# A change to a kernel

A Trainium2 kernel in raw Bass. Each change is traced through the code before it is run; then its result is given, and at the end why.

## The inputs

From the reference program:

~~~python
D_MODEL = 1024
BATCH = 1
SEQ = 512
DEPTH = 1
DEC_BATCH = 8
DEC_SEQ = 1
PAST_LEN = 256
PAGE_SIZE = 128
BRANCH_W = 512
CONV_W = BRANCH_W
CONV_K = 3
SB_HEADS = 8
SB_HEAD_DIM = 64
SB_W = SB_HEADS * SB_HEAD_DIM
SB_BIAS_INIT = -6.0
X_HEADS = 4
X_HEAD_DIM = 128
X_W = X_HEADS * X_HEAD_DIM
N_MEM = 256
N_BRANCH = 3
Q_BLOCK = 128
N_GROUPS = 4
EXPERTS_PER_GROUP = 8
N_EXPERTS = N_GROUPS * EXPERTS_PER_GROUP
TOP_K = 2
D_EXPERT = 512
MOE_BLOCK = 128
EPS = 1e-6
SPLIT_SIZES = (CONV_W, CONV_W, CONV_W, SB_W, SB_W, SB_W, X_W, N_BRANCH * D_MODEL)
SPLIT_POINTS = tuple(int(i) for i in np.cumsum(SPLIT_SIZES)[:-1])
D_IN = sum(SPLIT_SIZES)
kernel_name = 'hybrid_conv_stickbreak_memxattn_hmoe_step'
~~~

The reference program's inputs, by name, type and shape:

~~~text
x_prompt: float32 [1, 512, 1024]
x_sample: float32 [8, 1, 1024]
mem_prompt: float32 [1, 256, 1024]
cache_k: float32 [20, 128, 8, 64]
cache_v: float32 [20, 128, 8, 64]
cache_mem_k: float32 [8, 256, 4, 128]
cache_mem_v: float32 [8, 256, 4, 128]
state_conv: float32 [8, 2, 512]
page_table: int32 [8, 2]
norm1: float32 [1024]
w_in: float32 [1024, 6656]
conv_w: float32 [3, 512]
sb_bias: float32 [8]
mem_norm: float32 [1024]
w_mem_kv: float32 [1024, 1024]
q_norm: float32 [128]
k_norm: float32 [128]
w_branch: float32 [3, 512, 1024]
w_o: float32 [1024, 1024]
norm2: float32 [1024]
w_group: float32 [1024, 4]
b_group: float32 [4]
w_router: float32 [1024, 32]
b_router: float32 [32]
w1: float32 [32, 1024, 512]
w3: float32 [32, 1024, 512]
w2: float32 [32, 512, 1024]
~~~

## The kernel

This version passes the check below. Parts that the changes do not touch are left out, as marked.

~~~python
from contextlib import ExitStack
import concourse.bass as bass
from concourse import mybir
F32 = mybir.dt.float32
F32R = mybir.dt.float32r
I32 = mybir.dt.int32
ALU = mybir.AluOpType
ACT = mybir.ActivationFunctionType
AX = mybir.AxisListType
P = 128
D = 1024
SEQ = 512
NB = 8
TOK = SEQ + NB
NT = SEQ // P + 1
HALF_TOK = TOK // 2
KD = D // P
W = 512
CW = W // P
# ... lines 20 to 28 left out
DE = 512
# ... lines 30 to 33 left out
IN_CHUNKS = 28
RING = 4
U0, C0, B0, X0, V0, K0, Q0 = (CW * i for i in range(7))
PART1, FIRST = 4 * CW, 3 * CW
BRANCH_ORDER = (0, 2, 1)
YS_AT = (U0, B0, C0)
KEY_RING = 3
COLS = 32
WS, OUTS_KEPT = 3, 4
PER = P // COLS
CAP = 64
EXTRA = (2 * TOK) // CAP
BLOCKS = NE + EXTRA
SLOTS = BLOCKS * CAP
# ... lines 48 to 50 left out
def build(nc, io):
    ctx = ExitStack()
    with ctx:
# ... lines 54 to 70 left out
        def sem(name):
            return ctx.enter_context(nc.semaphore(name))
# ... lines 73 to 113 left out
        state = place("state", "x", 10240, [2 * W])
# ... lines 115 to 129 left out
        proj = place("proj", "ys", 0, [IN_CHUNKS, TOK])
# ... lines 131 to 135 left out
        w_mem = place("w_mem", "t", 29056, [KD, D])
# ... lines 137 to 152 left out
        y_hi_conv = [place(f"y_hi_conv{c}", region, at_chunk * chunk, [TOK], F32R) for c, (region, at_chunk) in enumerate(
            (("ys", C0 + 2), ("ys", C0 + 3), ("qk", V0 - FIRST + 2), ("qk", V0 - FIRST + 3)))]
        y_hi_x = place("y_hi_x", "ys", U0 * chunk, [CW, TOK], F32R)
        y_hi_sb = place("y_hi_sb", "ys", B0 * chunk, [CW, TOK], F32R)
        y_hi = (y_hi_conv, [y_hi_x[:, c, :] for c in range(CW)], [y_hi_sb[:, c, :] for c in range(CW)])
        w_br_hi = [place("w_br_hi_conv", "ys", (B0 + 3) * chunk, [CW, P], F32R),
# ... lines 159 to 161 left out
        prob_t = place("prob_t", "qk", (V0 - FIRST) * chunk, [2, SEQ])
        a_sb = place("a_sb", "qk", 0, [2, SCORE_N])
        w1_sb = [place("w1_a", "t", 0, [KD, DE]), place("w1_b", "ws", 16384, [KD, DE]), place("w1_c", "xn", 0, [KD, DE])]
        w3_sb = [place("w3_a", "t", 16384, [KD, DE]), place("w3_b", "qk", 0, [KD, DE]), place("w3_c", "ys", 0, [KD, DE])]
# ... lines 166 to 169 left out
        xg = [place(f"xg_{j}", "t", 44160 + 4096 * j, [D]) for j in range(WS)]
        xg_t = place("xg_t", "t", 56448, [2, KD, CAP])
        y_out = place("y_out", "ys", 16384, [OUTS_KEPT, DE])
        up_sb = place("up_sb", "t", 36992, [2, DE])
        gate_h = place("gate_h", "t", 41088, [CW, CAP])
        act_t = place("act_t", "t", 42112, [2, CW, CAP])
# ... lines 176 to 205 left out
        limits = route("limits", [TOK // CAP])
        over_part = route("over_part", [NE, TOK // CAP])
# ... lines 208 to 211 left out
        pos_at = place("pos_at", "t", 52576, [CAP])
# ... lines 213 to 224 left out
        steps = misc("steps", [EXTRA])
        tok_f = misc("tok_f", [NT])
        over_who = place("over_who", "t", 32768, [EXTRA, NE])
# ... lines 228 to 231 left out
        at_pos = place("at_pos", "t", 36992, [2 * NT, CAP])
        in_block = place("in_block", "t", 39552, [2 * NT, BLOCKS])
        over_cnt = misc("over_cnt", [EXTRA])
        over_i = misc("over_i", [EXTRA + 1], I32)
        slot_tok = misc("slot_tok", [BLOCKS], I32)
        slot_now = misc("slot_now", [WS], I32)
# ... lines 238 to 240 left out
        y_dram = nc.dram_tensor("y_dram", [SLOTS, D], F32, kind="Internal").ap()
        acc_all = ctx.enter_context(nc.psum_tensor("acc_all", [P, 8 * 512], F32))
        def bank(b, n=1):
            return acc_all[:, b * 512:(b + n) * 512]
        def acc_pair(b):
            return bank(b, 2).rearrange("p (a n) -> p a n", a=2)[:, :, 0:HALF_TOK]
        def halves(tile):
            return tile.rearrange("p (a n) -> p a n", a=2)
        def rows(tt):
            return P if tt < NT - 1 else NB
# ... lines 251 to 258 stand in the diff
        MS_MEM, MS_QX, MS_MK, MS_H = NT + 1, NT + 2, NT + 3, NT + 4
        xt_ps, xt_hi, xt_lo, xst_ps, xst_f = (sem(n) for n in ("xt_ps", "xt_hi", "xt_lo", "xst_ps", "xst_f"))
# ... lines 261 to 268 stand in the diff
        val_ld, mval_ld, val_used = [sem("val_ld0"), sem("val_ld1")], [sem("mval_ld0"), sem("mval_ld1")], sem("val_used")
        bq_ps, bq_used, dot_ok = sem("bq_ps"), sem("bq_used"), sem("dot_ok")
        cs_ps, cs_mx, cs_exp, cs_nrm, ct_ps, ct_sb, cy_ps, cy_sb = (sem(n) for n in (
            "cs_ps", "cs_mx", "cs_exp", "cs_nrm", "ct_ps", "ct_sb", "cy_ps", "cy_sb"))
        z_ps, z_read, ln_ok, sp_ok, sp_cut, s_ps, t_ok, t_cut, a_ok, y_ps, y_sb = (sem(n) for n in (
            "z_ps", "z_read", "ln_ok", "sp_ok", "sp_cut", "s_ps", "t_ok", "t_cut", "a_ok", "y_ps", "y_sb"))
        zs_ok, zsln_ok, zssp_ok, ss_ps, ts_ok, as_ok = (sem(n) for n in (
            "zs_ok", "zsln_ok", "zssp_ok", "ss_ps", "ts_ok", "as_ok"))
        zm_ps, zm_mx, pm_exp, pm_ok, pmt_ps, pmt_sb = (sem(n) for n in (
            "zm_ps", "zm_mx", "pm_exp", "pm_ok", "pmt_ps", "pmt_sb"))
        yg_sb, yt_ps, yt_sb = (sem(n) for n in ("yg_sb", "yt_ps", "yt_sb"))
# ... lines 280 to 288 stand in the diff
        h_ok, ht_ps, ht_sb, h_st = (sem(n) for n in ("h_ok", "ht_ps", "ht_sb", "h_st"))
# ... lines 290 to 296 stand in the diff
        ydr_st, ys_ld, y_done = [sem(f"ydr_st{j}") for j in range(OUTS_KEPT)], [sem(f"ys_ld{t}") for t in range(NT)], sem("y_done")
        (JOB_QSS, JOB_MT, JOB_V, JOB_STATE, JOB_MP, JOB_Q, JOB_QX, JOB_K, JOB_U, JOB_MK, JOBS) = (
            0, 1, 5, 10, 11, 15, 16, 17, 22, 23, 25)
        START_TILES = (NT - 1, 0, 1, 2, 3)
        def cols(b, first, n):
            return acc_all[:, b * 512 + first:b * 512 + first + n]
        MERGE_TILES = (0, NT - 1, 1, 2, 3)
        ZM_AT, PMT_AT, SUMS_AT = 0, 256, 0
# ... lines 305 to 312 left out
        def _(sp):
            for t in START_TILES:
                if t == NT - 1:
                    sp.dma_start(x_in[0:NB, t, :], io["x_sample"].rearrange("b s d -> (b s) d")).then_inc(x_ld[t], 16)
                else:
                    sp.dma_start(x_in[:, t, :], io["x_prompt"].rearrange("b s d -> (b s) d")[tok(t), :]).then_inc(x_ld[t], 16)
            sp.dma_start(norm1_t[:, :], io["norm1"]).then_inc(norm_ld, 16)
            for j in range(2):
                sp.dma_start(w_raw[:, j, :, :], io["w_in"][j]).then_inc(w_ld[j], 16)
            for tile, name in ((mnorm_t, "mem_norm"), (qnorm_t, "q_norm")):
                sp.dma_start(tile[:, :], io[name]).then_inc(small_ld, 16)
            for j in range(2, RING):
                sp.dma_start(w_raw[:, j, :, :], io["w_in"][j]).then_inc(w_ld[j], 16)
            sp.dma_start(mem_in[:, :, :], io["mem_prompt"].rearrange("b (t p) d -> p (b t) d", p=P)).then_inc(mem_ld, 16)
            sp.dma_start(conv_t[:, :, :], io["conv_w"]).then_inc(small_ld, 16)
            sp.dma_start(sbias_bc[:, :], io["sb_bias"].partition_broadcast(P)).then_inc(small_ld, 16)
            sp.dma_start(knorm_bc[:, :], io["k_norm"].partition_broadcast(P)).then_inc(small_ld, 16)
            sp.dma_start(rbias_bc[:, :], io["router_b"].partition_broadcast(P)).then_inc(small_ld, 16)
            def load_chunk(m):
                sp.wait_ge(w_used, m - RING + 1)
# ... lines 333 to 349 stand in the diff
                load_chunk(m + RING)
                if m == 20:
                    sp.wait_ge(tp_sb, JOB_V + NT)
                    for tt in range(NT - 1):
                        sp.dma_start(io["v_p"][tok(tt), :], v_tok[:, tt, :]).then_inc(mid_st, 16)
                    sp.dma_start(io["v_s"], v_s[0:NB, :]).then_inc(mid_st, 16)
                if m == 24:
                    sp.wait_ge(tp_sb, JOB_MP + 4)
                    sp.dma_start(io["mem_v"].rearrange("(t p) c -> p t c", p=P), mv[:, :, :]).then_inc(mid_st, 16)
                    for n in range(RING):
                        load_branch(n)
                if m == 25:
                    sp.wait_ge(mk_ok, 1)
                    sp.dma_start(io["mem_k"].rearrange("(t p) c -> p t c", p=P), mk[:, :, :]).then_inc(mid_st, 16)
                    sp.dma_start(io["conv_s"][:, 0, :], state[0:NB, W:2 * W]).then_inc(mid_st, 16)
            for tt in range(NT):
# ... lines 366 to 368 left out
                else:
                    sp.dma_start(io["k_s"], k_s[0:NB, :]).then_inc(mid_st, 16)
            sp.wait_ge(tp_sb, JOB_U + 1)
            sp.dma_start(io["conv_p"], conv_out[0:2, :]).then_inc(mid_st, 16)
            sp.dma_start(io["conv_s"][:, 1, :], conv_out[2:2 + NB, :]).then_inc(mid_st, 16)
            w1_d = io["w1"].rearrange("e (p k) n -> e p k n", p=P)
            w3_d = io["w3"].rearrange("e (p k) n -> e p k n", p=P)
# ... lines 376 to 381 left out
            sp.wait_ge(y_sb, HEADS)
            sp.wait_ge(yt_sb, 4)
            sp.dma_start(w_o[:, :, :], io["w_o"].rearrange("(k p) n -> p k n", p=P)).then_inc(wo_ld, 16)
            sp.dma_start(x1[:, 0:NT - 1, :], io["x_prompt"].rearrange("b (t p) d -> p (b t) d", p=P)).then_inc(x1_ld, 16)
            sp.dma_start(x1[0:NB, NT - 1, :], io["x_sample"].rearrange("b s d -> (b s) d")).then_inc(x1_ld, 16)
            for j in range(RING):
                n = 2 * KD + j
                sp.wait_ge(mg_ok, n + 3)
# ... lines 390 to 414 stand in the diff
                for j in range(WS):
                    load_expert(WS * i + WS + j, j, WS * i + j + 1)
            for e in range(NE // WS * WS, NE):
                load_expert(e, e % WS, e - WS + 1)
            sp.wait_ge(over_ok, 1)
            n_extra = sp.value_load(over_i[0:1, EXTRA:EXTRA + 1], min_val=0, max_val=EXTRA)
            with sp.If(n_extra > 0):
                with sp.Fori(0, EXTRA) as i:
# ... lines 423 to 434 stand in the diff
                    sp.dma_start(io["y_s"], x1[0:NB, tt, :]).then_inc(out_st, 16)
            sp.wait_ge(out_st, 16 * NT)
            for j in range(2):
                sp.wait_ge(kout_st[j], 32)
        @block.gpsimd
        def _(pool):
            steps_done = [0]
            def link(ins):
# ... lines 443 to 457 left out
            pool.dma_start(page_i[:, :], io["page_table"].rearrange("b j -> (b j)").partition_broadcast(P)).then_inc(page_ld, 16)
# ... lines 459 to 503 left out
            pool.iota(steps[:, :], pattern=[[1, EXTRA]], base=0, channel_multiplier=0,
                      allow_small_or_imprecise_dtypes=True).then_inc(pool_step, 1)
            pool.iota(first_slot[:, :], pattern=[[CAP, NE]], base=0, channel_multiplier=0,
# ... lines 507 to 509 left out
            pool.iota(limits[:, :], pattern=[[CAP, TOK // CAP]], base=CAP, channel_multiplier=0,
                      allow_small_or_imprecise_dtypes=True).then_inc(pool_step, 1)
            pool.iota(block_at[:, :], pattern=[[CAP, BLOCKS + 1]], base=0, channel_multiplier=0,
                      allow_small_or_imprecise_dtypes=True).then_inc(pool_step, 1)
            pool.iota(pos_at[:, :], pattern=[[1, CAP]], base=-CAP, channel_multiplier=0,
# ... lines 515 to 525 left out
            def gather(slot, block):
                pool.tensor_copy(slot_now[0:CAP, slot:slot + 1], slot_tok[0:CAP, bass.ds(block, 1)]).then_inc(now_ok, 1)
                pool.wait_ge(now_ok, block + 1)
                pool.sem_inc(carried_pool, 1)
                pool.indirect_dma_start(
                    out=xg[slot][0:CAP, :], out_offset=None, in_=h_dram,
                    in_offset=bass.IndirectOffsetOnAxis(ap=slot_now[0:CAP, slot:slot + 1], axis=0)).then_inc(xg_ld[slot], 16)
            for j in range(WS):
                gather(j, j)
            with pool.Fori(0, NE // WS - 1) as i:
                for j in range(WS):
                    pool.wait_ge(xgt_ps, WS * i + j + 1)
                    gather(j, WS * i + j + WS)
# ... lines 539 to 556 stand in the diff
                    in_offset=bass.IndirectOffsetOnAxis(ap=d[0:rows(tt), tt:tt + 1], axis=0)).then_inc(ys_ld[tt], 16)
        @block.tensor
        def _(pe):
            def turn(out, in_, k):
                return pe.transpose(out, in_, ident[0:k, 0:k])
            pe.wait_ge(consts, 5)
            pe.wait_ge(xn_ok, 1)
            for k in range(KD):
                mm = turn(cols(2, 384 + k * NB, NB), x_in[0:NB, NT - 1, k * P:(k + 1) * P], NB)
# ... lines 566 to 608 left out
            def turn_tokens(n, first, tt):
                out = job_bank(n)
                for c in range(CW):
                    mm = turn(out[0:rows(tt), c * P:(c + 1) * P], proj[:, first + c, tok(tt)], P)
# ... lines 613 to 620 left out
            def project_memory(q):
                mt, half = divmod(q, 2)
                out = job_bank(JOB_MP + q)
                for k in range(KD):
                    mm = pe.matmul(out, mem_t[:, k, mt * P:(mt + 1) * P], w_mem[:, k, half * W:(half + 1) * W],
                                   start=(k == 0), stop=(k == KD - 1))
                mm.then_inc(tp_ps, 1)
            for m in range(PART1, IN_CHUNKS):
                project(m, m % RING)
                if m == 16:
                    pe.wait_ge(qxsq_ok, 1)
                    out = job_bank(JOB_QSS)
                    for tt in range(NT):
                        for h in range(XH):
                            mm = pe.matmul(out[0:rows(tt), tt * XH + h:tt * XH + h + 1], qx_sq[:, h, tok(tt)],
                                           ones[:, 0:1], start=True, stop=True)
                    mm.then_inc(tp_ps, 1)
                    pe.wait_ge(xn_ok, NT + 2)
                elif m in (17, 18):
                    turn_memory(2 * (m - 17))
                    turn_memory(2 * (m - 17) + 1)
# ... lines 642 to 654 stand in the diff
                elif m == 24:
                    turn_tokens(JOB_Q, Q0, NT - 1)
                    pe.wait_ge(qxn_ok, 1)
                    turn_tokens(JOB_QX, X0, NT - 1)
                elif m == 25:
                    for tt in range(3):
                        turn_tokens(JOB_K + tt, K0, tt)
                elif m == 26:
                    for tt in range(3, NT):
                        turn_tokens(JOB_K + tt, K0, tt)
                elif m == 27:
                    pe.wait_ge(u_ok, CW)
                    out = job_bank(JOB_U)
                    for c in range(CW):
                        mm = turn(out[0:2 + NB, c * P:(c + 1) * P], proj[:, C0 + c, SEQ - 2:TOK], P)
# ... lines 670 to 695 left out
            def cross_scores(u):
                h, part = divmod(u, 2)
# ... lines 698 to 700 left out
                for t in range(2):
                    mm = pe.matmul(out[:, t, :], proj[:, X0 + h, tok(2 * part + t)], mk_t[:, h, :], start=True, stop=True)
                mm.then_inc(cs_ps, 1)
            def turn_probs(u):
                h, part = divmod(u, 2)
# ... lines 706 to 770 left out
            def scores(h):
# ... lines 772 to 774 left out
                for kb in range(4):
                    mm = pe.matmul(acc_all[:, SCORE_AT[kb]:SCORE_AT[kb] + SEQ - kb * P],
                                   proj[r:r + HD, K0 + c, kb * P:(kb + 1) * P], proj[r:r + HD, Q0 + c, kb * P:SEQ],
                                   start=True, stop=True, skip_group_check=True)
                mm.then_inc(z_ps, 1)
            def suffix_sums(h):
# ... lines 781 to 783 left out
                for kb in (0, 1, 3, 2):
                    if kb == 2 and h + 1 < HEADS:
                        pe.wait_ge(z_read, h + 2)
                    mm = pe.matmul(acc_all[:, SUM_AT[kb]:SUM_AT[kb] + SEQ - kb * P], tri_from[:, :],
                                   sp_sb[:, h % 2, SCORE_AT[kb]:SCORE_AT[kb] + SEQ - kb * P], start=True, stop=(kb == 3),
                                   skip_group_check=True)
                    for later in range(kb + 1, 4):
                        off = (later - kb) * P
                        mm = pe.matmul(acc_all[:, SUM_AT[kb] + off:SUM_AT[kb] + SEQ - kb * P], ones[:, :],
                                       sp_sb[:, h % 2, SCORE_AT[later]:SCORE_AT[later] + SEQ - later * P],
                                       start=False, stop=(later == 3), skip_group_check=True)
                mm.then_inc(s_ps, 1)
            def values(h):
# ... lines 797 to 800 left out
                for kb in range(4):
                    mm = pe.matmul(bank(5)[r:r + HD, kb * P:SEQ], v_tok[:, kb, h * HD:(h + 1) * HD],
                                   a_sb[:, h % 2, SCORE_AT[kb]:SCORE_AT[kb] + SEQ - kb * P],
# ... lines 804 to 881 left out
            def merge_out(n):
                i, half = divmod(n, 2)
# ... lines 884 to 913 left out
            pe.wait_ge(mg_ok, GATES + 2)
# ... lines 915 to 944 left out
            for q in range(2 * NT):
                n = rows(q % NT)
                mm = pe.matmul(bank(3)[0:CAP, 0:BLOCKS], at_pos[0:n, q, :], in_block[0:n, q, :], start=(q == 0),
                               stop=(q == 2 * NT - 1))
            mm.then_inc(ids_ps, 1)
            def expert(w, slot, n, loads):
                pe.wait_ge(xg_ld[w], 16 * loads)
                pe.sem_inc(carried_pe, 1)
# ... lines 953 to 961 stand in the diff
                mm.then_inc(up_ps, 1)
                pe.wait_ge(up_ok, n + 1)
                for c in range(CW):
                    mm = turn(bank(6)[:, c * P:(c + 1) * P], up_sb[:, slot, c:DE:CW], P)
                mm.then_inc(upt_ps, 1)
                pe.wait_ge(w2_ld[w], 16 * loads)
                pe.wait_ge(actt_ok, n + 1)
                pe.wait_ge(y2_sb, n + 1)
                for c in range(CW):
                    pe.matmul(bank(7)[0:CAP, :], act_t[:, slot, c, :], w2_sb[w][:, c, 0:DE], start=(c == 0),
                              stop=(c == CW - 1))
                    mm = pe.matmul(bank(7)[CAP:P, :], act_t[:, slot, c, :], w2_sb[w][:, c, DE:D], start=(c == 0),
                                   stop=(c == CW - 1))
                mm.then_inc(y2_ps, 1)
            both = 2 * WS
            with pe.Fori(0, NE // both) as i:
                for j in range(both):
                    expert(j % WS, j % 2, both * i + j, 2 * i + j // WS + 1)
            for e in range(NE // both * both, NE):
                expert(e % WS, e % 2, e, e // WS + 1)
            pe.wait_ge(over_ok, 1)
            n_extra = pe.value_load(over_i[0:1, EXTRA:EXTRA + 1], min_val=0, max_val=EXTRA)
            with pe.If(n_extra > 0):
                with pe.Fori(0, EXTRA) as i:
                    with pe.If(n_extra > i):
                        expert(0, 0, NE + i, -(-NE // WS) + 1 + i)
        @block.scalar
        def _(act):
# ... lines 990 to 997 left out
            def root(i):
                t = START_TILES[i]
# ... lines 1000 to 1002 left out
            for i, t in enumerate(START_TILES):
# ... lines 1004 to 1015 left out
            def split(slot, loads):
                act.wait_ge(w_ld[slot], loads)
# ... lines 1018 to 1025 left out
            act.activation(xn_hi[:, :, SEQ:TOK], xst_tmp[:, :, :], ACT.Copy).then_inc(xt_hi, 1)
            split_chunk(1)
            act.wait_ge(norm_ld, 16)
            for k in range(KD):
                act.wait_ge(xt_ps, k + 1)
                act.activation(xn_hi[:, k, 0:SEQ], bank(4 + k % 4), ACT.Copy, scale=norm1_t[:, k:k + 1]).then_inc(xt_hi, 1)
            split_chunk(2)
            split_chunk(3)
            for m in range(RING):
                copy_chunk(m, m, proj[:, FIRST + m, :])
                if m < 2:
                    act.wait_ge(mem_ld, 16)
# ... lines 1038 to 1044 left out
            with act.Fori(1, PART1 // RING) as i:
                for j in range(RING):
                    split((j + 2) % RING, 16 * i + (16 if j < 2 else 32))
                    copy_chunk(RING * i + j, j, proj[:, bass.ds(RING * i + j + FIRST, 1), :].rearrange("p o n -> p (o n)"))
            for m in range(PART1, IN_CHUNKS):
                split_chunk(m + 2)
                if m == 16:
                    act.wait_ge(pj_sb, RING + 2)
                    act.activation(qx_sq[:, :, :], proj[:, X0:X0 + XH, :], ACT.Square).then_inc(qxsq_ok, 1)
# ... lines 1054 to 1057 left out
                copy_chunk(m, m % RING, proj[:, m - PART1, :])
# ... lines 1059 to 1065 left out
            def split_branch(n, slot, group, loads):
                act.wait_ge(br_ld[slot], loads)
# ... lines 1068 to 1070 left out
            def turned_out(u):
                act.wait_ge(ct_ps, u + 1)
                act.activation(prob_t[:, :, u % 2 * 2 * P:(u % 2 + 1) * 2 * P], bank(7).rearrange("p (t n) -> p t n", t=2),
                               ACT.Copy).then_inc(ct_sb, 1)
            def load_memory_values(b):
                if b == 0:
                    act.wait_ge(mid_st, MID_STORES)
                else:
                    act.wait_ge(val_used, b)
# ... lines 1080 to 1086 stand in the diff
            for n in range(KD):
                split_branch(n, n % RING, 0, 16 * (n // RING + 1))
                split_chunk(IN_CHUNKS + n + 2)
                sigmoid(n, 0)
                u, h, part = n, n // 2, n % 2
                if n >= 1:
                    turned_out(u - 1)
                act.wait_ge(cs_mx, u + 1)
                if u >= 2:
                    act.wait_ge(ct_ps, u - 1)
                out = bank(6).rearrange("p (t m) -> p t m", t=2)
                for t in range(2):
                    col = (2 * part + t) * XH + h
# ... lines 1100 to 1109 left out
                if n % 2 == 0 and n >= 2:
                    act.wait_ge(cy_ps, n // 2)
                    act.activation(proj[:, B0 + n // 2 - 1, 0:SEQ], bank(7), ACT.Copy).then_inc(cy_sb, 1)
# ... lines 1113 to 1132 left out
            def stick_out(h):
                r, c = HD * (h % 2), h // 2
                act.wait_ge(y_ps, h + 1)
                act.activation(proj[r:r + HD, C0 + c, 0:SEQ], bank(5)[r:r + HD, :], ACT.Copy).then_inc(y_sb, 1)
            act.wait_ge(small_ld, 16 * 6)
            front(0)
            act.wait_ge(cy_ps, XH)
            act.activation(proj[:, B0 + XH - 1, 0:SEQ], bank(7), ACT.Copy).then_inc(cy_sb, 1)
# ... lines 1141 to 1143 left out
            act.activation(y_hi_x[:, :, :], proj[:, B0:B0 + CW, :], ACT.Copy).then_inc(xt_hi, 1)
# ... lines 1145 to 1169 left out
            act.activation(y_hi_sb[:, :, :], proj[:, C0:C0 + CW, :], ACT.Copy).then_inc(xt_hi, 1)
            with act.Fori(0, KD // RING) as i:
                for j in range(RING):
                    n = 2 * KD + RING * i + j
                    split_branch(n, j, 2, 16 * (i + 2 * KD // RING + 1))
                    loads = 16 * (2 * KD // RING + 7) + 16 * i + (16 if j < 2 else 32)
                    if j < 2:
                        split((j + 2) % RING, loads)
                    else:
                        with act.If(i < 1):
                            split((j + 2) % RING, loads)
# ... lines 1181 to 1193 left out
            for i, tt in enumerate(MERGE_TILES):
# ... lines 1195 to 1208 left out
            act.activation(logits_t[0:NR, 0:SEQ], bank(6)[0:NR, :], ACT.Copy).then_inc(lgt_sb, 1)
            act.activation(logits_t[0:NR, SEQ:TOK], bank(7)[0:NR, 0:NB], ACT.Copy).then_inc(lgt_sb, 1)
# ... lines 1211 to 1214 left out
            def block_act(slot, n, store, stored):
                act.wait_ge(upt_ps, n + 1)
                up = bank(6).rearrange("p (c t) -> p c t", c=CW)
                act.activation(gate_h[:, :, :], up[:, :, 0:CAP], ACT.Sigmoid).then_inc(sig_ok, 1)
                act.wait_ge(y2_ps, n + 1)
                act.wait_ge(ydr_st[slot], stored)
                act.activation(y_out[:, slot, :], bank(7), ACT.Copy).then_inc(y2_sb, 1)
                act.wait_ge(y2_sb, n + 2)
# ... lines 1223 to 1229 stand in the diff
            act.wait_ge(over_ok, 1)
            n_extra = act.value_load(over_i[0:1, EXTRA:EXTRA + 1], min_val=0, max_val=EXTRA)
            with act.If(n_extra > 0):
                with act.Fori(0, EXTRA) as i:
                    with act.If(n_extra > i):
                        block_act(0, NE + i, y_dram[bass.ds((NE + i) * CAP, CAP), :],
                                  32 * (NE // OUTS_KEPT + 1) + 32 * i)
        @block.vector
        def _(dve):
# ... lines 1239 to 1244 left out
            def mean_square(i):
                t = START_TILES[i]
# ... lines 1247 to 1250 left out
            for i, t in enumerate(START_TILES):
# ... lines 1252 to 1263 left out
            dve.wait_ge(norm_ld, 16)
# ... lines 1265 to 1269 left out
            dve.tensor_tensor(xn_lo[:, :, SEQ:TOK], xst_tmp[:, :, :], xn_hi[:, :, SEQ:TOK].bitcast(F32),
                              ALU.subtract).then_inc(xt_lo, 1)
            rest_chunk(1)
            for k in range(KD):
                dve.wait_ge(xt_hi, k + 2)
                dve.scalar_tensor_tensor(out=xn_lo[:, k, 0:SEQ], in0=bank(4 + k % 4), scalar=norm1_t[:, k:k + 1],
                                         in1=xn_hi[:, k, 0:SEQ].bitcast(F32), op0=ALU.mult, op1=ALU.subtract).then_inc(xt_lo, 1)
# ... lines 1277 to 1284 left out
            dve.wait_ge(page_ld, 16)
# ... lines 1286 to 1307 left out
            dve.wait_ge(small_ld, 16 * 6)
            for m in range(PART1, IN_CHUNKS):
# ... lines 1310 to 1336 left out
                elif m in (20, 21, 22, 23):
                    mt, half = divmod(m - 20, 2)
                    n = JOB_MP + m - 20
                    take(n, (mk, mv)[half][:, mt, :], job_out(n))
                    if m == 20:
                        dve.wait_ge(qxsq_ok, 1)
                        dve.tensor_scalar(proj[:, X0:X0 + XH, :], proj[:, X0:X0 + XH, :], qnorm_t[:, 0:1], None,
                                          ALU.mult).then_inc(qxn_ok, 1)
# ... lines 1345 to 1369 left out
                if 21 <= m < 21 + CW:
                    c = m - 21
                    dve.wait_ge(pj_sb, PART1 + C0 + c + 3)
                    dve.tensor_tensor(proj[:, C0 + c, :], proj[:, C0 + c, :], proj[:, U0 + c, :], ALU.mult).then_inc(u_ok, 1)
                    dve.wait_ge(u_ok, c + 1)
                    link(dve.tensor_scalar(proj[:, c, :], proj[:, C0 + c, :], conv_t[:, 2, c:c + 1], None, ALU.mult))
                    for back in (1, 2):
                        tap = conv_t[:, 2 - back, c:c + 1]
                        dve.scalar_tensor_tensor(out=proj[:, c, back:SEQ], in0=proj[:, C0 + c, 0:SEQ - back], scalar=tap,
                                                 in1=proj[:, c, back:SEQ], op0=ALU.mult, op1=ALU.add)
                        link(dve.scalar_tensor_tensor(out=proj[:, c, SEQ:TOK], in0=state_t[:, 2 - back, c, :],
                                                      scalar=tap, in1=proj[:, c, SEQ:TOK], op0=ALU.mult, op1=ALU.add))
                if m == 27:
                    take(JOB_U, conv_out[0:2 + NB, :], job_out(JOB_U)[0:2 + NB, :])
                    for q in range(2):
# ... lines 1385 to 1391 stand in the diff
                total, gate = halves(place), halves(gate_sb[:, n % 2, :])
                if n < KD:
                    dve.tensor_tensor(total, gate, part, ALU.mult).then_inc(mg_ok, 1)
                else:
                    dve.tensor_tensor(gate, gate, part, ALU.mult).then_inc(term_ok, 1)
                    dve.wait_ge(term_ok, n - KD + 1)
                    dve.tensor_tensor(total, total, gate, ALU.add).then_inc(mg_ok, 1)
            def dots(n):
# ... lines 1400 to 1405 left out
                else:
                    dve.wait_ge(mid_st, MID_STORES)
# ... lines 1408 to 1422 left out
            def rest_inputs(group, hi):
                dve.wait_ge(xt_hi, KD + 2 + group)
                first = YS_AT[group]
                if group == 0:
                    for c in range(CW):
                        last = dve.tensor_tensor(y_lo[:, first + c, :], proj[:, first + c, :], hi[c][:, :].bitcast(F32),
                                                 ALU.subtract)
                else:
                    last = dve.tensor_tensor(y_lo[:, first:first + CW, :], proj[:, first:first + CW, :],
# ... lines 1432 to 1435 left out
            for n in range(KD):
                u, h, part = n, n // 2, n % 2
# ... lines 1438 to 1443 left out
                col = 2 * part * XH + h
# ... lines 1445 to 1469 left out
            for g in range(2):
                dve.wait_ge(yt_ps, g + 1)
                turned = bank(5 - g).rearrange("p (c s x) -> p c s x", c=CW, s=PER)
                for c in range(XH):
                    last = dve.tensor_copy(proj[:, B0 + c, SEQ + PER * g:SEQ + PER * (g + 1)], turned[:, c, :, c])
# ... lines 1475 to 1490 left out
            for h in range(HEADS):
# ... lines 1492 to 1504 left out
                elif h >= 6:
# ... lines 1506 to 1508 left out
                    for c in range(CW):
                        for r in range(2):
                            pr = slice(r * HD, (r + 1) * HD)
                            last = dve.tensor_copy(proj[pr, C0 + c, SEQ + PER * g:SEQ + PER * (g + 1)],
# ... lines 1513 to 1541 left out
            for i, tt in enumerate(MERGE_TILES):
# ... lines 1543 to 1603 left out
            link(dve.tensor_tensor(over_part[:, :, :], bc(count[:, :].unsqueeze(2), [P, NE, TOK // CAP]),
                                   bc(limits[:, :].unsqueeze(1), [P, NE, TOK // CAP]), ALU.is_gt))
# ... lines 1606 to 1609 left out
            link(dve.tensor_scalar(over_slot[:, :], over_slot[:, :], float(CAP), float((NE - 1) * CAP), ALU.mult, ALU.add))
# ... lines 1611 to 1613 left out
            link(dve.tensor_scalar(over[:, :, :], rank, float(CAP), None, ALU.is_ge))
# ... lines 1615 to 1624 left out
            for which in range(2):
                v = in_block[:, which * NT:(which + 1) * NT, :]
                last = dve.tensor_tensor(v, v, bc(tok_f[:, :].unsqueeze(2), [P, NT, BLOCKS]), ALU.mult)
            link(last)
            link(dve.scalar_tensor_tensor(out=place_in[:, :], in0=place_in[:, :], scalar=-float(CAP), in1=dests[:, :],
                                          op0=ALU.mult, op1=ALU.add))
            dve.tensor_tensor(at_pos[:, :, :], bc(place_in[:, :].unsqueeze(2), [P, q_n, CAP]),
                              bc(pos_at[:, :].unsqueeze(1), [P, q_n, CAP]), ALU.is_equal).then_inc(dest_ok, 1)
            link(dve.tensor_copy(dest1_i[:, :], dest1))
            link(dve.tensor_copy(dest2_i[:, :], dest2))
            link(dve.tensor_tensor(over_who[:, :, :], bc(steps[:, :].unsqueeze(2), [P, EXTRA, NE]),
                                   bc(extra_end[:, :].unsqueeze(1), [P, EXTRA, NE]), ALU.is_ge))
            link(dve.tensor_reduce(over_cnt[:, :], over_who[:, :, :], AX.X, ALU.add))
            link(dve.tensor_scalar(over_cnt[:, :], over_cnt[:, :], float(NE - 1), None, ALU.min))
            link(dve.tensor_copy(over_i[:, 0:EXTRA], over_cnt[:, :]))
            dve.tensor_copy(over_i[:, EXTRA:EXTRA + 1], extra_end[:, NE - 1:NE]).then_inc(over_ok, 1)
            dve.wait_ge(ids_ps, 1)
            dve.tensor_copy(slot_tok[0:CAP, :], bank(3)[0:CAP, 0:BLOCKS]).then_inc(ids_ok, 1)
            def block_dve(slot, n):
# ... lines 1644 to 1649 left out
                dve.tensor_tensor(gate_h[:, :, :], gate_h[:, :, :], up[:, :, 0:CAP], ALU.mult).then_inc(half_ok, 1)
                dve.wait_ge(half_ok, n + 1)
                dve.tensor_tensor(act_t[:, slot, :, :], gate_h[:, :, :], up[:, :, CAP:P], ALU.mult).then_inc(actt_ok, 1)
            with dve.Fori(0, NE // 2) as i:
                for j in range(2):
                    block_dve(j, 2 * i + j)
            dve.wait_ge(over_ok, 1)
            n_extra = dve.value_load(over_i[0:1, EXTRA:EXTRA + 1], min_val=0, max_val=EXTRA)
            with dve.If(n_extra > 0):
# ... lines 1659 to 1665 stand in the diff
                                              in1=x1[0:n, tt, :], op0=ALU.mult, op1=ALU.add))
                dve.scalar_tensor_tensor(out=x1[0:n, tt, :], in0=yb[0:n, tt, :], scalar=gate2[0:n, tt:tt + 1],
                                         in1=x1[0:n, tt, :], op0=ALU.mult, op1=ALU.add).then_inc(y_done, 1)
INS = {
    "x_prompt": (1, SEQ, D), "x_sample": (NB, 1, D), "mem_prompt": (1, NM, D), "cache_k": None, "cache_v": None,
    "cache_mem_k": None, "cache_mem_v": None, "state_conv": None, "page_table": None, "norm1": None, "w_in": None,
    "conv_w": None, "sb_bias": None, "mem_norm": None, "w_mem_kv": None, "q_norm": None, "k_norm": None,
    "w_branch": None, "w_o": None, "norm2": None, "router_w": None, "router_b": None, "w1": None, "w3": None, "w2": None,
}
OUTS = (
    ("y_p", (1, SEQ, D)), ("y_s", (NB, 1, D)), ("k_p", (1, SEQ, HEADS, HD)), ("v_p", (1, SEQ, HEADS, HD)),
# ... lines 1677 to 1684 left out
def kernel(**inputs):
# ... lines 1686 to 1705 left out
    arrays, io = {}, {}
    for name in INS:
        v = np.ascontiguousarray(a[name])
        arrays["in_" + name] = v
        io[name] = nc.dram_tensor("in_" + name, v.shape, mybir.dt.from_np(v.dtype), kind="ExternalInput").ap()
    for name, shape in OUTS:
        io[name] = nc.dram_tensor("out_" + name, shape, F32, kind="ExternalOutput").ap().rearrange(FLAT[name])
# ... lines 1713 to 1715 left out
~~~

## The check

Each version is built for the chip and then run in the instruction-level simulator with its race detector on. The run must end, and the outputs must be finite and agree with the reference within bounds. A version can fail by a data race, a semaphore race, a deadlock, NaN or inf, wrong values, a read of memory that it has not written, or a refusal by the build. The simulator fills memory that was never written with NaN and refuses most reads of bytes that still belong to an earlier tile.

## Change 1, to the kernel above

~~~diff
--- before.py
+++ after.py
@@ -251,8 +251,8 @@
         def tok(tt):
             return slice(tt * P, tt * P + rows(tt))
         consts = sem("consts")
-        norm_ld, small_ld, mem_ld, wmem_ld, state_ld, page_ld = (sem(n) for n in (
-            "norm_ld", "small_ld", "mem_ld", "wmem_ld", "state_ld", "page_ld"))
+        norm_ld, small_ld, mem_ld, proj_ld, page_ld = (sem(n) for n in (
+            "norm_ld", "small_ld", "mem_ld", "proj_ld", "page_ld"))
         x_ld = [sem(f"x_ld{t}") for t in range(NT)]
         dve_step, act_step, pool_step = sem("dve_step"), sem("act_step"), sem("pool_step")
         sumsq_ok, ms_ok, sqrt_ok, xn_ok = (sem(n) for n in ("sumsq_ok", "ms_ok", "sqrt_ok", "xn_ok"))
@@ -261,8 +261,8 @@
         w_ld = [sem(f"w_ld{j}") for j in range(RING)]
         split_hi, split_lo, w_used, pj_sb = (sem(n) for n in ("split_hi", "split_lo", "w_used", "pj_sb"))
         tp_ps, tp_sb = sem("tp_ps"), sem("tp_sb")
-        conv_ok, u_ok, qxsq_ok, qxn_ok = (sem(n) for n in (
-            "conv_ok", "u_ok", "qxsq_ok", "qxn_ok"))
+        u_ok, qxsq_ok, qxn_ok = (sem(n) for n in (
+            "u_ok", "qxsq_ok", "qxn_ok"))
         mk_ok = sem("mk_ok")
         kout_st, mid_st, out_st = [sem("kout_st0"), sem("kout_st1")], sem("mid_st"), sem("out_st")
         rows_ok, key_ld = sem("rows_ok"), [sem(f"key_ld{j}") for j in range(KEY_RING)]
@@ -280,9 +280,8 @@
         br_ld = [sem(f"br_ld{j}") for j in range(RING)]
         wb_hi, wb_lo = sem("wb_hi"), sem("wb_lo")
         gt_ps, gt_sb, br_ps, term_ok, mg_ok = (sem(n) for n in ("gt_ps", "gt_sb", "br_ps", "term_ok", "mg_ok"))
-        GATES, MID_STORES = 3 * KD, 16 * 11
+        GATES, MID_STORES = 3 * KD, 16 * (11 + EXTRA * CAP // SEQ)
         POOL_CONSTS = 3 + 9 + 2
-        fill_st = sem("fill_st")
         carried_pe, carried_pool = sem("carried_pe"), sem("carried_pool")
         wo_ld, x1_ld, route_ld, wo_ps, x1_ok = (sem(n) for n in ("wo_ld", "x1_ld", "route_ld", "wo_ps", "x1_ok"))
         part_ps, part_sb = sem("part_ps"), sem("part_sb")
@@ -290,7 +289,8 @@
         lgt_ps, lgt_sb, lg_ps, lg_max, lg_exp, pick_ok, rank_ps, dest_ok, ids_ps, ids_ok, over_ok = (
             sem(n) for n in ("lgt_ps", "lgt_sb", "lg_ps", "lg_max", "lg_exp", "pick_ok", "rank_ps",
                              "dest_ok", "ids_ps", "ids_ok", "over_ok"))
-        w13_ld, w2_ld = [sem(f"w13_ld{j}") for j in range(WS)], [sem(f"w2_ld{j}") for j in range(WS)]
+        w13_ld = [[sem(f"w13_ld{j}{part}") for part in "ab"] for j in range(WS)]
+        w2_ld = [sem(f"w2_ld{j}") for j in range(WS)]
         now_ok, xgt_ps, xgt_sb, up_ps, up_ok, upt_ps, sig_ok, half_ok, actt_ok, y2_ps, y2_sb = (sem(n) for n in (
             "now_ok", "xgt_ps", "xgt_sb", "up_ps", "up_ok", "upt_ps", "sig_ok", "half_ok", "actt_ok", "y2_ps", "y2_sb"))
         xg_ld = [sem(f"xg_ld{j}") for j in range(WS)]
@@ -333,17 +333,17 @@
                 sp.dma_start(w_raw[:, m % RING, :, :], io["w_in"][m]).then_inc(w_ld[m % RING], 16)
             load_chunk(RING)
             load_chunk(RING + 1)
-            sp.dma_start(w_mem[:, :, :], io["w_mem_kv"].rearrange("(k p) n -> p k n", p=P)).then_inc(wmem_ld, 16)
+            sp.dma_start(w_mem[:, :, :], io["w_mem_kv"].rearrange("(k p) n -> p k n", p=P)).then_inc(proj_ld, 16)
             load_chunk(RING + 2)
             load_chunk(RING + 3)
             with sp.Fori(1, PART1 // RING) as i:
                 for j in range(RING):
                     sp.wait_ge(w_used, RING * i + j + 1)
                     sp.dma_start(w_raw[:, j, :, :], io["w_in"][RING * i + RING + j]).then_inc(w_ld[j], 16)
-            sp.dma_start(state[0:NB, :], io["state_conv"].rearrange("b j c -> b (j c)")).then_inc(state_ld, 16)
+            sp.dma_start(state[0:NB, :], io["state_conv"].rearrange("b j c -> b (j c)")).then_inc(proj_ld, 16)
             for part in range(EXTRA * CAP // SEQ):
                 at_row = NE * CAP + part * SEQ
-                sp.dma_start(y_dram[at_row:at_row + SEQ, :], io["x_prompt"].rearrange("b s d -> (b s) d")).then_inc(fill_st, 16)
+                sp.dma_start(y_dram[at_row:at_row + SEQ, :], io["x_prompt"].rearrange("b s d -> (b s) d")).then_inc(mid_st, 16)
             def load_branch(n):
                 sp.dma_start(w_br[:, n % RING, :, :], io["w_branch"][n]).then_inc(br_ld[n % RING], 16)
             for m in range(PART1, IN_CHUNKS):
@@ -390,25 +390,28 @@
                 sp.dma_start(w_raw[:, j, :, :], io["w_in"][IN_CHUNKS + RING + n]).then_inc(w_ld[j], 16)
                 load_branch(n + RING)
             sp.wait_ge(mid_st, MID_STORES)
-            sp.dma_start(w1_sb[0][:, :, :], w1_d[0]).then_inc(w13_ld[0], 16)
-            sp.dma_start(w3_sb[0][:, :, :], w3_d[0]).then_inc(w13_ld[0], 16)
+            def load_up(e, j, *which):
+                for part in range(2):
+                    ks = slice(part * KD // 2, (part + 1) * KD // 2)
+                    for tiles, dram in (which,) if which else ((w1_sb, w1_d), (w3_sb, w3_d)):
+                        sp.dma_start(tiles[j][:, ks, :], dram[e][:, ks, :]).then_inc(w13_ld[j][part], 16)
+            load_up(0, 0)
             sp.wait_ge(mg_ok, GATES + 2)
             sp.dma_start(norm2_bc[:, :], io["norm2"].partition_broadcast(P)).then_inc(route_ld, 16)
             sp.dma_start(w_r[:, :, :], io["router_w"]).then_inc(route_ld, 16)
             sp.dma_start(w2_sb[0][:, :, :], w2_d[0]).then_inc(w2_ld[0], 16)
-            sp.dma_start(w1_sb[1][:, :, :], w1_d[1]).then_inc(w13_ld[1], 16)
+            load_up(1, 1, w1_sb, w1_d)
             sp.wait_ge(wo_ps, 2 * NT)
-            sp.dma_start(w3_sb[1][:, :, :], w3_d[1]).then_inc(w13_ld[1], 16)
+            load_up(1, 1, w3_sb, w3_d)
             sp.dma_start(w2_sb[1][:, :, :], w2_d[1]).then_inc(w2_ld[1], 16)
             sp.wait_ge(lgt_ps, 1)
-            sp.dma_start(w1_sb[2][:, :, :], w1_d[2]).then_inc(w13_ld[2], 16)
+            load_up(2, 2, w1_sb, w1_d)
             sp.wait_ge(h_st, 16 * NT)
-            sp.dma_start(w3_sb[2][:, :, :], w3_d[2]).then_inc(w13_ld[2], 16)
+            load_up(2, 2, w3_sb, w3_d)
             sp.dma_start(w2_sb[2][:, :, :], w2_d[2]).then_inc(w2_ld[2], 16)
             def load_expert(e, j, before):
                 sp.wait_ge(up_ps, before)
-                sp.dma_start(w1_sb[j][:, :, :], w1_d[e]).then_inc(w13_ld[j], 16)
-                sp.dma_start(w3_sb[j][:, :, :], w3_d[e]).then_inc(w13_ld[j], 16)
+                load_up(e, j)
                 sp.wait_ge(y2_ps, before)
                 sp.dma_start(w2_sb[j][:, :, :], w2_d[e]).then_inc(w2_ld[j], 16)
             with sp.Fori(0, NE // WS - 1) as i:
@@ -423,12 +426,11 @@
                     with sp.If(n_extra > i):
                         e = sp.value_load(over_i[0:1, bass.ds(i, 1)], min_val=0, max_val=NE - 1)
                         sp.wait_ge(y2_ps, NE + i)
-                        sp.dma_start(w1_sb[0][:, :, :], w1_d[e]).then_inc(w13_ld[0], 16)
-                        sp.dma_start(w3_sb[0][:, :, :], w3_d[e]).then_inc(w13_ld[0], 16)
+                        load_up(e, 0)
                         sp.dma_start(w2_sb[0][:, :, :], w2_d[e]).then_inc(w2_ld[0], 16)
             sp.wait_ge(mid_st, MID_STORES)
-            for tt in range(NT):
-                sp.wait_ge(y_done, tt + 1)
+            for i, tt in enumerate(START_TILES):
+                sp.wait_ge(y_done, i + 1)
                 if tt < NT - 1:
                     sp.dma_start(io["y_p"][tok(tt), :], x1[:, tt, :]).then_inc(out_st, 16)
                 else:
@@ -539,18 +541,17 @@
             for n in range(NE // WS * WS, NE):
                 pool.wait_ge(xgt_ps, n - WS + 1)
                 gather(n % WS, n)
+            pool.wait_ge(over_ok, 1)
+            n_extra = pool.value_load(over_i[0:1, EXTRA:EXTRA + 1], min_val=0, max_val=EXTRA)
             for j in range(OUTS_KEPT):
                 pool.wait_ge(ydr_st[j], 32 * (NE // OUTS_KEPT + 1))
-            pool.wait_ge(over_ok, 1)
-            n_extra = pool.value_load(over_i[0:1, EXTRA:EXTRA + 1], min_val=0, max_val=EXTRA)
             with pool.If(n_extra > 0):
                 with pool.Fori(0, EXTRA) as i:
                     with pool.If(n_extra > i):
                         pool.wait_ge(xgt_ps, NE + i)
                         gather(0, NE + i)
                         pool.wait_ge(ydr_st[0], 32 * (NE // OUTS_KEPT + 2) + 32 * i)
-            for n in range(2 * NT):
-                tt, which = divmod(n, 2)
+            for tt, which in ((tt, which) for tt in START_TILES for which in range(2)):
                 buf, d = ((ya, dest1_i), (yb, dest2_i))[which]
                 pool.indirect_dma_start(
                     out=buf[0:rows(tt), tt, :], out_offset=None, in_=y_dram,
@@ -642,13 +643,13 @@
                 elif m == 19:
                     for tt in range(NT):
                         turn_tokens(JOB_V + tt, V0, tt)
-                    pe.wait_ge(state_ld, 16)
+                    pe.wait_ge(proj_ld, 32)
                     out = job_bank(JOB_STATE)
                     for q in range(2 * CW):
                         mm = turn(out[:, q * NB:(q + 1) * NB], state[0:NB, q * P:(q + 1) * P], NB)
                     mm.then_inc(tp_ps, 1)
                 elif m in (20, 21, 22, 23):
-                    pe.wait_ge(wmem_ld, 16)
+                    pe.wait_ge(proj_ld, 32)
                     if m == 20:
                         pe.wait_ge(tp_sb, JOB_MT + 4)
                     project_memory(m - 20)
@@ -953,9 +954,11 @@
                 for k in range(KD):
                     mm = turn(bank(4)[:, k * CAP:(k + 1) * CAP], xg[w][0:CAP, k:D:KD], CAP)
                 mm.then_inc(xgt_ps, 1)
-                pe.wait_ge(w13_ld[w], 32 * loads)
+                pe.wait_ge(w13_ld[w][0], 32 * loads)
                 pe.wait_ge(xgt_sb, n + 1)
                 for k in range(KD):
+                    if k == KD // 2:
+                        pe.wait_ge(w13_ld[w][1], 32 * loads)
                     pe.matmul(bank(5)[0:CAP, :], xg_t[:, slot, k, :], w1_sb[w][:, k, :], start=(k == 0), stop=(k == KD - 1))
                     mm = pe.matmul(bank(5)[CAP:P, :], xg_t[:, slot, k, :], w3_sb[w][:, k, :], start=(k == 0),
                                    stop=(k == KD - 1))
@@ -1080,7 +1083,7 @@
                 for v in (b, b + 1):
                     act.dma_start(vals[:, v % 2, :, :], io["cache_mem_v"][v].rearrange("(t p) c -> p t c", p=P)
                                   ).then_inc(mval_ld[v % 2], 16)
-            act.wait_ge(conv_ok, 1)
+            act.wait_ge(u_ok, CW + 1)
             for c in range(CW):
                 ins = act.activation(y_hi_conv[c][:, :], proj[:, U0 + c, :], ACT.Copy)
             ins.then_inc(xt_hi, 1)
@@ -1223,7 +1226,6 @@
                 for half in range(2):
                     act.dma_start(store[:, half * DE:(half + 1) * DE], y_out[half * CAP:(half + 1) * CAP, slot, :]
                                   ).then_inc(ydr_st[slot], 16)
-            act.wait_ge(fill_st, 16 * (EXTRA * CAP // SEQ))
             with act.Fori(0, NE // OUTS_KEPT) as i:
                 for j in range(OUTS_KEPT):
                     block_act(j, OUTS_KEPT * i + j, y_dram[bass.ds((OUTS_KEPT * i + j) * CAP, CAP), :], 32 * i + 32)
@@ -1385,7 +1387,7 @@
                         n = JOB_MK + q
                         take(n, mk_t[:, 2 * q:2 * q + 2, :], job_out(n).rearrange("p (h m) -> p h m", h=2))
                     dve.wait_ge(pj_sb, IN_CHUNKS + 2)
-                    dve.tensor_tensor(proj[:, 0:CW, :], proj[:, 0:CW, :], proj[:, B0:B0 + CW, :], ALU.mult).then_inc(conv_ok, 1)
+                    dve.tensor_tensor(proj[:, 0:CW, :], proj[:, 0:CW, :], proj[:, B0:B0 + CW, :], ALU.mult).then_inc(u_ok, 1)
             def merge(n, place, part):
                 dve.wait_ge(gt_sb, n + 1)
                 dve.wait_ge(br_ps, n + 1)
@@ -1659,7 +1661,7 @@
                 with dve.Fori(0, EXTRA) as i:
                     with dve.If(n_extra > i):
                         block_dve(0, NE + i)
-            for tt in range(NT):
+            for tt in START_TILES:
                 n = rows(tt)
                 dve.wait_ge(ys_ld[tt], 32)
                 link(dve.scalar_tensor_tensor(out=x1[0:n, tt, :], in0=ya[0:n, tt, :], scalar=gate1[0:n, tt:tt + 1],
~~~

### Trace

1. Hunks in order.
   - `wmem_ld` and `state_ld` become `proj_ld`.
   - `conv_ok` is dropped.
   - `MID_STORES` grows by `16 * (EXTRA * CAP // SEQ)`, and `fill_st` is dropped.
   - `w13_ld` becomes two semaphores per slot.
   - SP: `w_mem` and `state` loads increment `proj_ld`; the `y_dram` fills increment `mid_st`.
   - SP: `load_up` splits each w1 and w3 load into k halves; the extra path uses it too; the final stores follow `START_TILES`.
   - Pool: the `over_ok` wait and `value_load` precede the `ydr_st` waits; the final gathers follow `START_TILES`.
   - PE: waits 32 on `proj_ld` at m 19 and at 20 to 23; `expert` waits on half a, then on half b at k = 4.
   - ACT: `u_ok` at CW + 1 replaces `conv_ok`; the `fill_st` wait is removed.
   - DVE: the conv product increments `u_ok`; the final loop follows `START_TILES`.

2. Semaphore budget: the Trainium skill overview gives 256 per core. Removed: one of the `wmem_ld`/`state_ld` pair, `conv_ok` and `fill_st`, three in all. Added: `w13_ld` goes from 3 to 6, also three. The total does not move.

3. `proj_ld`. Can 32 be met by anything but both loads? The increments are `w_mem` 16 and `state` 16, and both waits ask for 32. The DMA page warns that two DMAs in flight on one semaphore make intermediate values ambiguous; 32 is the full sum, so both have landed. Can PE at m = 19 wait for something SP has not reached? SP issues `state` after its Fori and before `load_chunk(20)`. The Fori needs `w_used` up to 4*3 + 3 + 1 = 16, which PE supplies with chunks before 16. `w_mem` is issued earlier still. No cycle. The later SP read of `state[0:NB, W:2 * W]` follows `mk_ok`. PE's old wait of `state_ld` 16 at m = 19 has become one that also includes `w_mem`, so any order that ran through PE remains.

4. `mid_st` count. EXTRA = 2*520 // 64 = 16, so the added term is 16*64 // 512 = 2 and `MID_STORES` = 16*13 = 208. Increments: `v_p` 4, `v_s` 1, `mem_v` 1, `mem_k` 1, `conv_s` row 0 1, `k_s` 1, `conv_p` 1, `conv_s` row 1 1, which is 11, plus the two fills, which is 13. The printed waits on `mid_st` (two on SP, one on ACT, one on DVE) all ask for the full sum, so no partial value is used. The fills depend on nothing later than the SP Fori, so adding them to the sum cannot form a cycle.

5. The removed `fill_st` wait on ACT. Does anything still order the fill of `y_dram` rows 2048 to 3071 before ACT's extra stores and Pool's final gathers? SP passes `sp.wait_ge(mid_st, MID_STORES)` before `load_up(0, 0)`. That load increments `w13_ld[0]`; PE waits on it, then increments `up_ps` and later `upt_ps` and `y2_ps`; `block_act` waits on `upt_ps` and `y2_ps` before its `act.dma_start`. Those stores increment `ydr_st`, which Pool awaits before gathering. The chain closes on printed lines, even without the `mid_st` wait in `load_memory_values`.

6. `u_ok`. DVE increments it at c = 0 to 3, values 1 to 4, and once more at the product, value 5. Could ACT's wait for CW + 1 = 5 pass early? Only four increments precede the product, so 5 needs the product itself. Could PE's `pe.wait_ge(u_ok, CW)` be met by a different increment? All come from DVE; the PSUM page calls that queue strict FIFO, and the product sits after the four in program order. At 4 all the `proj[:, C0 + c, :]` products are written. If 5 is already there, the product has written only `proj[:, 0:CW, :]`, while PE reads C0 = 4 onward. DVE's own waits of c + 1 meet the same increments as before.

7. `load_up` syntax and shapes. `for tiles, dram in (which,) if which else (...)` takes the whole conditional as its iterable. With `w1_sb, w1_d` passed, `which` is that pair, `(which,)` holds one pair, and it unpacks properly. With nothing passed both pairs are iterated. `part * KD // 2` gives 0 and 4, `(part + 1) * KD // 2` gives 4 and 8. Both sides are [128, 4, 512], and each partition's source is 8 KiB contiguous because of `"e (p k) n -> e p k n"`. The dynamic `e` indexes dim 0 as earlier, and the k slice is static. The two halves cover k 0 to 7 with no overlap.

8. `w13_ld` counts. Per load, semaphore a gets w1 half a 16 and w3 half a 16, which is 32; b gets the same. For slots 1 and 2 the w1 and w3 calls are separate, still one of each per half. PE waits `32 * loads` on each. First trip: expert 0 has loads 1, 32. Middle: expert 9 in slot 0 has i = 1, j = 3, loads 2 + 1 + 1 = 4, and experts 0, 3, 6, 9 are four loads, 128. Last: expert 31 in slot 1 has loads 11, 352; slot 1 holds experts 1, 4, ..., 31, eleven. Extra 0 in slot 0 has loads 12, and slot 0 holds 0, 3, ..., 30, eleven, plus the extra.

9. Can a later load fill an earlier count? `load_expert` waits `up_ps` at `before`; that increment follows all w1 and w3 matmuls of the slot's former user, and so both waits. Extra loads wait `y2_ps` NE + i, stronger still. So at most one load per half semaphore is outstanding, and 32 * loads means both of its DMAs landed. Matmuls for k = 0 to 3 read only `ks` 0:4 under a; k = 4 to 7 read under b. A wait inside the accumulation changes no flag: `start` remains at k = 0 and bank 5 has no new writer. The overwrite of a slot is guarded by the same waits as earlier.

10. Pool reorder. Is `over_ok` produced without waiting for Pool's later work? DVE increments it before `block_dve` starts, and all its inputs precede it. Reading `over_i` right after `over_ok` is ordered. The `ydr_st` waits of 32*9 = 288 still stand before the If and the final gathers, so `ya` and `yb` are written no sooner relative to the stores. The extra-path wait, 320 + 32*i, is unchanged.

11. Final order. START_TILES is (4, 0, 1, 2, 3). Pool issues both gathers of a tile to `ys_ld[tt]`, 32 in total, and the buffers are indexed by `tt`, so issue order does not alias. DVE waits `ys_ld[tt]` 32 per tile, so a late completion of another tile cannot satisfy it. DVE increments `y_done` once per tile in the same order. SP waits i + 1: at i = 0 it stores tile 4 to `y_s`, at i = 1 tile 0, at i = 4 tile 3. Had only one side been reordered, SP would store an unfinished tile; the printed `for tt in START_TILES` on DVE closes this. `out_st` still totals 16*NT = 80.

12. Weighing. Every merged semaphore is awaited at a full or in-order count, each split one has matching totals, and the reordered tail agrees on Pool, DVE and SP. The riskiest new access is the PE read of w1 and w3 for k 4 to 7, closed by `pe.wait_ge(w13_ld[w][1], 32 * loads)`; the next is the fill of `y_dram`, closed by the chain in step 5. Users of the dropped names in unprinted lines cannot be examined. The forecast is a pass.

Verdict before the run: it passes the check (chance of passing: 92 in 100).

### Result

The version passed the check.

## Why change 1 passed

A near version failed with a semaphore race:

~~~text
SemaphoreRace: PE (I-4601) waits for semaphore $226 w13_ld1 >= 32, which can be met by SP (I-444) (incremented it to 32) and also by SP (I-446) (incremented it to 64): on hardware the wait may pass after either.
~~~

From that version to this one (the hunks that bear on the fault; 10 others are left out):

~~~diff
--- before.py
+++ after.py
@@ -291,5 +290,6 @@
             sem(n) for n in ("lgt_ps", "lgt_sb", "lg_ps", "lg_max", "lg_exp", "pick_ok", "rank_ps",
                              "dest_ok", "ids_ps", "ids_ok", "over_ok"))
-        w13_ld, w2_ld = [sem(f"w13_ld{j}") for j in range(WS)], [sem(f"w2_ld{j}") for j in range(WS)]
+        w13_ld = [[sem(f"w13_ld{j}{part}") for part in "ab"] for j in range(WS)]
+        w2_ld = [sem(f"w2_ld{j}") for j in range(WS)]
         now_ok, xgt_ps, xgt_sb, up_ps, up_ok, upt_ps, sig_ok, half_ok, actt_ok, y2_ps, y2_sb = (sem(n) for n in (
             "now_ok", "xgt_ps", "xgt_sb", "up_ps", "up_ok", "upt_ps", "sig_ok", "half_ok", "actt_ok", "y2_ps", "y2_sb"))
@@ -391,9 +391,9 @@
                 load_branch(n + RING)
             sp.wait_ge(mid_st, MID_STORES)
-            def load_up(e, j):
+            def load_up(e, j, *which):
                 for part in range(2):
                     ks = slice(part * KD // 2, (part + 1) * KD // 2)
-                    sp.dma_start(w1_sb[j][:, ks, :], w1_d[e][:, ks, :]).then_inc(w13_ld[j], 16)
-                    sp.dma_start(w3_sb[j][:, ks, :], w3_d[e][:, ks, :]).then_inc(w13_ld[j], 16)
+                    for tiles, dram in (which,) if which else ((w1_sb, w1_d), (w3_sb, w3_d)):
+                        sp.dma_start(tiles[j][:, ks, :], dram[e][:, ks, :]).then_inc(w13_ld[j][part], 16)
             load_up(0, 0)
             sp.wait_ge(mg_ok, GATES + 2)
@@ -401,12 +401,12 @@
             sp.dma_start(w_r[:, :, :], io["router_w"]).then_inc(route_ld, 16)
             sp.dma_start(w2_sb[0][:, :, :], w2_d[0]).then_inc(w2_ld[0], 16)
-            sp.dma_start(w1_sb[1][:, :, :], w1_d[1]).then_inc(w13_ld[1], 32)
+            load_up(1, 1, w1_sb, w1_d)
             sp.wait_ge(wo_ps, 2 * NT)
-            sp.dma_start(w3_sb[1][:, :, :], w3_d[1]).then_inc(w13_ld[1], 32)
+            load_up(1, 1, w3_sb, w3_d)
             sp.dma_start(w2_sb[1][:, :, :], w2_d[1]).then_inc(w2_ld[1], 16)
             sp.wait_ge(lgt_ps, 1)
-            sp.dma_start(w1_sb[2][:, :, :], w1_d[2]).then_inc(w13_ld[2], 32)
+            load_up(2, 2, w1_sb, w1_d)
             sp.wait_ge(h_st, 16 * NT)
-            sp.dma_start(w3_sb[2][:, :, :], w3_d[2]).then_inc(w13_ld[2], 32)
+            load_up(2, 2, w3_sb, w3_d)
             sp.dma_start(w2_sb[2][:, :, :], w2_d[2]).then_inc(w2_ld[2], 16)
             def load_expert(e, j, before):
@@ -955,9 +955,9 @@
                     mm = turn(bank(4)[:, k * CAP:(k + 1) * CAP], xg[w][0:CAP, k:D:KD], CAP)
                 mm.then_inc(xgt_ps, 1)
-                pe.wait_ge(w13_ld[w], 64 * loads - 32)
+                pe.wait_ge(w13_ld[w][0], 32 * loads)
                 pe.wait_ge(xgt_sb, n + 1)
                 for k in range(KD):
                     if k == KD // 2:
-                        pe.wait_ge(w13_ld[w], 64 * loads)
+                        pe.wait_ge(w13_ld[w][1], 32 * loads)
                     pe.matmul(bank(5)[0:CAP, :], xg_t[:, slot, k, :], w1_sb[w][:, k, :], start=(k == 0), stop=(k == KD - 1))
                     mm = pe.matmul(bank(5)[CAP:P, :], xg_t[:, slot, k, :], w3_sb[w][:, k, :], start=(k == 0),
~~~

The split weight load could most easily have broken at the two waits inside `expert`. The near version kept one semaphore per slot. It waited for `64 * loads - 32` before k = 0 and for `64 * loads` at k = 4. In slot 1 the first load of w1 and the first load of w3 were whole-tile DMAs, each adding 32.

For expert 1 the first wait is 32. The message says that I-444 brought `w13_ld1` to 32 and I-446 brought it to 64, and that either can meet the wait. They are the first w1 and w3 loads of slot 1: each adds 32, and no other printed DMA adds to `w13_ld[1]` before them. At 32 the w3 tile need not have landed, yet the k = 0 matmul reads it. The DMA page gives the same rule: DMAs in flight on one semaphore make an intermediate value ambiguous, and only the full sum shows that all data has landed.

This version has one semaphore per half. `load_up` adds 16 for w1 and 16 for w3 to `w13_ld[j][part]`, and PE waits for `32 * loads` on each, always the full sum. `sp.wait_ge(up_ps, before)` holds back the next load until the matmuls behind both waits are done. The call `load_up(1, 1, w1_sb, w1_d)` and its w3 twin give slot 1 the same counts.

On a chip. No chip run of this version is shown, and a pass in the simulator leaves that open.

The trace in hindsight. The forecast was right. Steps 8 and 9 decided it: each half semaphore receives 32 per load, and no later load of a slot starts before its former user is past both waits. The recount agrees: 32 for expert 0, 128 for expert 9, 352 for expert 31, and loads 12 for extra block 0. `MID_STORES` is 16 * 13 = 208, and three semaphores are removed and three added.



The pass settles the doubt in step 12 about the dropped names in unprinted lines. Step 5 closed the removed `fill_st` wait on printed lines.

To carry over. When one load is split into parts that are awaited separately, check that each increment that a wait does not count is ordered after that wait or after the increments that it counts; otherwise give each part its own semaphore.
